# A change to a kernel

A Trainium2 kernel in raw Bass. Each change is traced through the code before it is run; then its result is given, and at the end why.

## The inputs

From the reference program:

~~~python
D_MODEL = 1024
BATCH = 1
SEQ = 2048
DEPTH = 2
GRID_W = 64
CTX_LEN = 256
N_MIXERS = 2
N_A = (DEPTH + 1) // 2
N_B = DEPTH // 2
N_HEADS = 8
NOPE_DIM = 128
ROPE_DIM = 64
V_DIM = 128
Q_LORA = 384
KV_LORA = 256
ATTN_W = N_HEADS * V_DIM
MLA_IN = Q_LORA + KV_LORA + ROPE_DIM + ATTN_W
ROPE_BASE = 10000.0
Q_BLOCK = 128
CONV_W = D_MODEL
CONV_K = 31
CONV_PAD = CONV_K // 2
EPS = 1e-6
kernel_name = "hybrid_mla_conformer_prefix_dit"
_drawn_inputs = setup_inputs
def setup_inputs(seed: int = 0) -> dict:
    key = jax.random.key(seed)
    ks = iter(jax.random.split(key, 32))
    f32 = jnp.float32
    def nrm(shape, scale):
        return jax.random.normal(next(ks), shape, f32) * scale
    d = D_MODEL
    return {
        "x": nrm((BATCH, SEQ, d), 1.0),
        "c": nrm((BATCH, d), 1.0),
        "ctx": nrm((BATCH, CTX_LEN, d), 1.0),
        "c_ctx": nrm((d,), 1.0),
        "w_mod": nrm((DEPTH, d, 3 * d), 0.3 * d ** -0.5),
        "b_mod": nrm((DEPTH, 3 * d), 0.01),
        "g_pre": 1.0 + nrm((DEPTH, d), 0.02),
        "g_post": 1.0 + nrm((DEPTH, d), 0.02),
        "mla_w_in": nrm((N_A, d, MLA_IN), d ** -0.5),
        "mla_g_q": 1.0 + nrm((N_A, Q_LORA), 0.02),
        "mla_w_uq": nrm((N_A, Q_LORA, N_HEADS * (NOPE_DIM + ROPE_DIM)), Q_LORA ** -0.5),
        "mla_g_kv": 1.0 + nrm((N_A, KV_LORA), 0.02),
        "mla_w_ukv": nrm((N_A, KV_LORA, N_HEADS * (NOPE_DIM + V_DIM)), KV_LORA ** -0.5),
        "mla_w_o": nrm((N_A, ATTN_W, d), ATTN_W ** -0.5),
        "cv_w_in": nrm((N_B, d, 3 * CONV_W), d ** -0.5),
        "cv_w_dw": nrm((N_B, CONV_K, 1, CONV_W), CONV_K ** -0.5),
        "cv_b_dw": nrm((N_B, CONV_W), 0.01),
        "cv_g_ln": 1.0 + nrm((N_B, CONV_W), 0.02),
        "cv_b_ln": nrm((N_B, CONV_W), 0.01),
        "cv_w_o": nrm((N_B, CONV_W, d), CONV_W ** -0.5),
    }
def setup_inputs(seed=0):
    import zlib
    import numpy as np
    out = dict(_drawn_inputs(seed))
    spreads = {}
    factors = {'ctx': 5.01,
     'c_ctx': 3.106,
     'b_mod': 3.262,
     'g_pre': 8.0,
     'g_post': 8.0,
     'mla_g_q': 8.0,
     'mla_g_kv': 8.0,
     'cv_b_dw': 46.778,
     'cv_g_ln': 35.909,
     'cv_b_ln': 64.0}
    for name, (base, spread) in spreads.items():
        noise = np.random.default_rng([zlib.crc32(name.encode()), seed]).standard_normal(out[name].shape)
        drawn = base * np.exp(spread * noise) if base else spread * noise
        out[name] = __import__('jax').numpy.asarray(drawn.astype(out[name].dtype))
    for name, factor in factors.items():
        out[name] = (out[name] * factor).astype(out[name].dtype)
    return out
~~~

## The kernel

This version passes the check below. Parts that the changes do not touch are left out, as marked.

~~~python
import itertools
from contextlib import ExitStack
import numpy as np
import concourse.bass as bass
from concourse import mybir
F32 = mybir.dt.float32
F32R = mybir.dt.float32r
ALU = mybir.AluOpType
ACT = mybir.ActivationFunctionType
AXX = mybir.AxisListType.X
P = 128
D = 1024
# ... lines 13 to 16 left out
NBLK = SEQ // BLK
# ... lines 18 to 27 left out
SCALE = (NOPE + ROPE) ** -0.5
NKT = TOK // P
NCHUNK = 5
MOD_TILES = 2 * 3 * KD
MOD_FIRST = 2 * KD
MOD_LATER = MOD_TILES - MOD_FIRST
def chunk(c):
    return slice(c * BLK, min((c + 1) * BLK, TOK))
class Chain:
    def __init__(self, eng, sem, base=0):
        self.eng, self.sem, self.base, self.n = eng, sem, base, 0
    def __call__(self, ins):
        self.n += 1
        ins.then_inc(self.sem, 1)
        self.eng.wait_ge(self.sem, self.base + self.n)
class Net:
    def __init__(self, nc, stack):
        self.nc, self.stack = nc, stack
    def sem(self, name):
        return self.nc.alloc_semaphore(name=name)
    def sems(self, name, n):
        return [self.sem(f"{name}{i}") for i in range(n)]
CW_HOME = 194560
HOMES = (0, 1, 3, 2)
FIRST_HOME = 110592
TAPPED = (0, 2, 4)
LOAD_AT = ((0, 8), (2, 8), (4, 9))
TURN_AT = ((2, 8), (4, 9), (6, 7))
SUM_AT = ((3, 1), (5, 1), (7, 0))
TAP_RUNS = (((0, 10), (2, 6)), ((2, 11), (4, 7)), ((4, 11), (6, 5)))
STEP_LIST = [(g, s) for g in range(KD) for s in range({6: 10, 7: 8}.get(g, 12))]
def spread(first, last):
    run = STEP_LIST[STEP_LIST.index(first):STEP_LIST.index(last) + 1]
    upto = [CONV_K * k // len(run) for k in range(len(run) + 1)]
    return [(*x, b - a) for x, a, b in zip(run, upto, upto[1:])]
TAP_STEPS = [x for run in TAP_RUNS for x in spread(*run)]
FIRST_BYTES = 16 * TOK + 40 * BLK
def placed(nc, name, shape, dtype, at):
    with ExitStack() as st:
        if at:
            st.enter_context(nc.sbuf_tensor("to_" + name, [P, at // 4], F32))
        return st.enter_context(nc.sbuf_tensor(name, shape, dtype))
def load_first(nc, net, sp, pieces):
    for x in pieces:
        if x < 2 * NCHUNK:
            dst, src, sem = ((net.kr_raw, net.kr, net.s_krin), (net.k_raw, net.kn[0], net.s_k1))[x // NCHUNK]
            sp.dma_start(dst[:, chunk(x % NCHUNK)], src[:, chunk(x % NCHUNK)]).then_inc(sem, 16)
        elif x == 2 * NCHUNK:
            sp.dma_start(net.qst[:, 0], net.qn[0, :, 0:BLK]).then_inc(net.s_q[0], 16)
        else:
            rows = slice((x - 2 * NCHUNK - 1) * ROPE, (x - 2 * NCHUNK) * ROPE)
            sp.dma_start(net.qrst[rows, 0], net.qr_heads[0, :, 0:BLK]).then_inc(net.s_q[0], 16)
def first_high(nc, net, act, step):
    if step == 0:
        act.wait_ge(net.s_krin, 16 * NCHUNK)
        nc.scalar.activation(net.krhi[:], net.kr_raw[:], ACT.Copy).then_inc(net.s_krhi, 1)
    if step == 1:
# ... lines 85 to 87 left out
    if step == 2:
# ... lines 89 to 91 left out
def first_low(nc, net, dve, step):
    if step == 0:
        dve.wait_ge(net.s_krhi, 1)
        nc.vector.tensor_tensor(net.krlo[:], net.kr_raw[:], net.krhi[:].bitcast(F32), ALU.subtract).then_inc(net.s_kr, 1)
    if step == 1:
# ... lines 97 to 100 left out
    if step == 2:
# ... lines 102 to 113 left out
    nc.vector.tensor_tensor(net.o_lo[:, p % 2], net.o_raw[:, p % 2], net.o_hi[:, p % 2].bitcast(F32),
                            ALU.subtract).then_inc(net.s_olo, 1)
def w_o0_high(nc, net, act, k):
    act.wait_ge(net.s_w0[k], 16)
    nc.scalar.activation(net.w0hi[:, k], net.w0raw[:, k], ACT.Copy).then_inc(net.s_w0hi, 1)
def w_o0_low(nc, net, dve, k):
    dve.wait_ge(net.s_w0hi, k + 1)
    nc.vector.tensor_tensor(net.w0lo[:, k], net.w0raw[:, k], net.w0hi[:, k].bitcast(F32),
                            ALU.subtract).then_inc(net.s_w0lo, 1)
def root_mean(nc, net, out, sums, n):
    return nc.scalar.activation(out, sums, ACT.Sqrt, scale=1.0 / n, bias=net.eps[:])
def split3(nc, out, whi, wlo, xhi, xlo, first, last):
    nc.tensor.matmul(out, whi, xhi, start=first, stop=False)
    nc.tensor.matmul(out, whi, xlo, start=False, stop=False)
    return nc.tensor.matmul(out, wlo, xhi, start=False, stop=last)
def scale_rows(nc, net, l, streams):
    scale = 3 * KD * l + KD
    return nc.vector.scalar_tensor_tensor(
        out=net.amul[:, l, :, 0:streams], in0=net.mod[:, scale:scale + KD, 0:streams], scalar=1.0,
        in1=net.gpre[:, l].unsqueeze(2).to_broadcast([P, KD, streams]), op0=ALU.add, op1=ALU.mult)
RAWS, GATES, QS, KEYS, VALS = (tuple(f"{n}{i}" for i in range(k)) for n, k in (("R", 6), ("G", 8), ("U", 6), ("K", 2), ("V", 2)))
CHUNKS = RAWS + GATES + QS + KEYS + VALS
FIRST = ("R3", "R4", "R0", "R1", "R2", "R5", "G0", "G1")
SLICES = tuple(f"S{k}" for k in range(KD))
ORDERS = [SLICES + tuple("G2 G3 G4 G5 K0 K1 V0 V1 U0 G6 U1 U2 U3 U4 G7 U5".split())]
ORDERS += [tuple("R3 R4 R5 R0 R1 R2 G0 G1 K0 G2 K1 G3 V0 G4 V1 U0 U1 U2 G5 U3 U4 G6 U5 G7".split())] * (NBLK - 2)
ORDERS += [tuple("R3 R4 R5 R0 R1 R2 G0 C3 C4 C5 G1 G2 K0 G3 K1 V0 V1 U0 U1 G4 U2 U3 G5 U4 U5 G6 G7".split())]
OPENING = {"rope_in": "S6", "cols": SLICES[1:] + ("G2",), "rows": SLICES[3:7], "x_root": "G3", "x_store": "G4", "x_spread": "G5",
           "scaled": ("K1", "V0", "V1", "G6", "U2", "U3", "U4", "G7"), "kv_sum": "G2", "kv_root": "G3", "kv_split": "G4",
           "q_sum": "G3", "q_root": "G4", "q_split": "K0", "k_rope": "G3"}
MIDDLE = {"rope_in": "R3", "cols": ("R3", "R4", "R5", "R0", "R1", "R2", "G0", "G1"), "rows": ("R3", "R4", "R5", "R0"),
          "x_root": "R1", "x_store": "R2", "x_spread": "G0", "scaled": ("G1", "K0", "G2", "K1", "G3", "V0", "G4", "V1"),
          "kv_sum": "R1", "kv_root": "R2", "kv_split": "G0", "q_sum": "G1", "q_root": "K0", "q_split": "G2", "k_rope": "G0"}
CLOSING = {**MIDDLE, "cols": (), "rows": (), "x_root": "", "x_store": "", "x_spread": "", "scaled": ("R3", "R4", "R5", "R0"),
           "q_sum": "C3", "q_root": "C4", "q_split": "C5"}
STEPS = [OPENING] + [MIDDLE] * (NBLK - 2) + [CLOSING]
CTX_COLS_AT, CTX_ROWS_AT = ("U3", "U4", "G6", "G7"), ("U1", "U2")
# ... lines 151 to 157 stand in the diff
    cols = [(net.x_cols, b * BLK, BLK) for b in range(NBLK)] + [(net.ctx_cols, 0, CTX)]
    LAST = NBLK - 1
    seq = [(t, n) for t in range(NBLK) for n in ORDERS[t]]
    NG = len(seq)
    start_of = [next(g for g, s in enumerate(seq) if s[0] == t) for t in range(NBLK)] + [NG]
    def outputs(t, name):
        kind, i = name[0], int(name[1])
        end = t == LAST
        if kind == "S":
            return [(n[0], int(n[1]), 0, BLK, False) for n in FIRST] if i == KD - 1 else []
        if kind in "RG":
            return [(kind, i, 0, BLK, False)]
        if kind == "C":
            return [("C", i, 0, CTX, True)]
        if kind == "U":
            return [("rope" if q < HEADS // 2 else "nope", q if q < HEADS // 2 else q - HEADS // 2, e, BLK, False)
                    for e, q in enumerate((2 * i, 2 * i + 1))]
        if kind == "K":
            return [("key", 4 * i + e, e, w, c) for w, c in ((BLK, False), (CTX, True))[:1 + end] for e in range(4)]
        return [("val", tt, i, BLK, c) for tiles, c in ((R, False), (CTX // P, True))[:1 + end] for tt in range(tiles)]
    outs = [outputs(*s) for s in seq]
    first_out = [sum(len(x) for x in outs[:g]) for g in range(NG + 1)]
    flat = [x for group in outs for x in group]
# ... lines 181 to 183 left out
    ob_of = [sum(in_ob[:o]) for o in range(len(flat))]
    roped = [sum(by_dve[:o]) + 0 for o in range(len(flat))]
    NOB, NROPES = sum(in_ob), sum(by_dve)
    def out_at(t, name):
        if t == 0 and name in FIRST:
            return first_out[KD - 1] + FIRST.index(name)
        return first_out[start_of[t] + ORDERS[t].index(name)]
    with nc.cleanup_on_exit(), ExitStack() as st:
        sb = lambda n, s, d=F32: st.enter_context(nc.sbuf_tensor("fr_" + n, s, d))
# ... lines 193 to 211 left out
        xhi, xlo = sb("xhi", [P, 5, BLK], F32R), sb("xlo", [P, 5, BLK], F32R)
        cond = [wmod2[:, 1], placed(nc, "fr_cond", [P, D], F32, 0)]
        chi, clo = sb("chi", [P, KKV, CTX], F32R), sb("clo", [P, KKV, CTX], F32R)
        cs = sb("cs", [P, 2, BLK])
        t2 = sb("t2", [P, BLK])
        rob = sb("rob", [P, 2, BLK])
        c_row = sb("c_row", [1, D])
        squared = [ob[:, 0:2], ob[:, 2:4], rs[:], rob[:]]
        msum = sb("msum", [P, MOD_FIRST, 2])
        sx, rx = sb("sx", [P, R]), sb("rx", [P, R])
        gq, gkv = sb("gq", [P, KQ]), sb("gkv", [P, KKV])
        wst2 = sb("w2", [P, D])
        ps = st.enter_context(nc.psum_tensor("fr_ps", [P, KD, BLK], F32))
        SUM = ps[:, 4:6]
        s_xc = net.sems("fr_x_cols_in", KD)
        s_mw, s_w = net.sems("fr_mod_in", MOD_FIRST), net.sems("fr_w_in", 3)
        s_st, s_rst = net.s_st, net.sems("fr_rstored", 2)
        s_c, s_again = net.sems("fr_c_in", 2), net.sems("fr_mod_again", 2)
        (s_small, s_gains, s_csilu, s_mdot, s_mod, s_amul, s_add, s_whi, s_wlo, s_ss, s_rt, s_rx, s_slice, s_h,
         s_hhi, s_hlo, s_out, s_eva, s_evd, s_sq, s_ssum, s_sum, s_root, s_rinv, s_xn, s_xhi, s_xlo, s_cs, s_rob,
         s_rope, s_kr, s_krot, s_const, s_xr, s_rxst, s_rxin, s_xsq, s_xadd, s_xroot, s_xinv) = (net.sem("fr_" + n) for n in (
             "small", "gains", "csilu", "mod_dot", "mod", "amul", "add", "whi", "wlo", "ss", "rt", "rx", "slice",
             "h", "hhi", "hlo", "out", "eva", "evd", "sq", "ssum", "sum", "root", "rinv", "xn", "xhi", "xlo", "cs_in",
# ... lines 235 to 241 stand in the diff
        def mod_weights(i):
            return net.mod_raw[:, i] if i < KD else wmod1[:, i - KD] if i < KD + MR else wmod2[:, 0]
        def after(t, name, names):
            p = ORDERS[t].index(name) - 1
            return p >= 0 and ORDERS[t][p] in names
        def w_slot(g):
            return wst2 if g % 3 == 2 else wst[:, g % 3]
        def width_of(name):
            return 2 * KQ * P if name[0] == "U" else D
        def norm_of(t, which):
            return 2 * t + (which == "q") if which != "c" else 2 * NBLK
        def width(b):
            return cols[b][2]
        def parts(which):
            return {"kv": (KQ, KKV, BLK), "q": (0, KQ, BLK), "c": (KQ, KKV, CTX)}[which]
        def done_parts(t, which):
            return 5 * t + (KKV if which == "q" else 0) if which != "c" else 5 * NBLK
        @block.sync
        def _(sp):
            def load_x(b, k):
                src, n, w = cols[b]
                if b:
                    sp.wait_ge(s_h, (b - 1) * KD + k + 1)
# ... lines 265 to 300 left out
            def stores(g):
                t, name = seq[g]
                cols = slice(t * BLK, (t + 1) * BLK)
                for o, (kind, i, e, w, ctx) in enumerate(outs[g], first_out[g]):
# ... lines 305 to 315 left out
                    b = ob_of[o] % 4
# ... lines 317 to 326 left out
            for g, (t, name) in enumerate(seq):
# ... lines 328 to 338 left out
                if t == 0 and name == "G7":
# ... lines 340 to 346 left out
                        sp.wait_ge(s_rope, 5 * t)
                    for i in range(2):
                        sp.dma_start(cs[:, i], net.rope_tab[i, :, t * BLK:(t + 1) * BLK]).then_inc(s_cs, 16)
                if name in at["cols"]:
                    load_x(t + 1, at["cols"].index(name))
                if name in at["rows"][:-1]:
                    load_rows(t + 1, at["rows"].index(name) + 1)
                if name == at["x_store"]:
                    store_roots(t + 1)
                if name == at["x_spread"]:
                    load_roots(t + 1)
                if name == "G5" and t + 2 <= LAST:
                    load_rows(t + 2, 0)
                if t == LAST - 1:
                    if name in CTX_COLS_AT:
                        for k in range(2):
                            load_x(t + 2, 2 * CTX_COLS_AT.index(name) + k)
                    if name in ("U0", "U1"):
                        load_rows(t + 2, int(name[1]))
                    if name == "U4":
                        store_roots(t + 2)
                    if name == "U5":
                        load_roots(t + 2)
                if g:
                    stores(g - 1)
                if t == LAST and name == "U0":
                    stored = ob_of[out_at(t, "G3")]
                    for k in range(4):
                        sp.wait_ge(s_st[k], 16 * len(range(k, stored, 4)))
                    for u in (5 * (t - 1), 5 * t):
                        sp.wait_ge(s_rst[u % 2], 16 * (u // 2 + 1))
                    sp.wait_ge(s_kr, 16)
                if t == LAST and name in FIRST_LOADS:
                    load_first(nc, net, sp, FIRST_LOADS[name])
            stores(NG - 1)
            net.front_stores = [16 * len(range(k, NOB, 4)) for k in range(4)]
            for k in range(2):
                sp.wait_ge(s_rst[k], 16 * len(range(k, NROPES + NBLK, 2)))
            sp.wait_ge(s_kr, 16)
        @block.tensor
        def _(pe):
            def block_sum():
                pe.wait_ge(s_c[0], 16)
                for half in range(2):
                    mm = nc.tensor.matmul(ps[:, half], net.ones[0:1, :], c_row[:, half * BLK:(half + 1) * BLK], start=True,
                                          stop=True)
                mm.then_inc(s_xroot, 1)
                pe.wait_ge(s_xadd, 3)
                nc.tensor.matmul(SUM[:, 0], net.ones[:], squared[0][:, 0], start=True, stop=False).then_inc(s_xroot, 1)
                pe.wait_ge(s_xadd, 4)
                nc.tensor.matmul(SUM[:, 0], net.ones[:], t2[:], start=False, stop=True).then_inc(s_xroot, 1)
            def first_slice(k, ws):
                w = lambda side, o: side[:, ws, o * P:(o + 1) * P]
# ... lines 400 to 435 left out
            for g, (t, name) in enumerate(seq):
# ... lines 437 to 443 left out
                for o, (kind, i, e, w, ctx) in enumerate(outs[g], first_out[g]):
# ... lines 445 to 450 left out
                        hb = 0 if ctx else hs
                        for k in range(KD):
                            if ctx and i == 3:
                                pe.wait_ge(s_hlo, NBLK * KD + k + 1)
                            if kind == "R" and i == 3:
                                pe.wait_ge(s_hlo, t * KD + k + 1)
                            c = slice(k * P, (k + 1) * P)
                            mm = split3(nc, out, whi[:, ws, c], wlo[:, ws, c], hhi[hb][:, k, 0:w], hlo[hb][:, k, 0:w],
                                        k == 0, k == KD - 1)
                    elif kind == "val":
                        n = slice(i * P, (i + 1) * P)
                        for k in range(KKV):
                            c = slice(k * BLK, (k + 1) * BLK)
                            a, b = (chi[:, k, n], clo[:, k, n]) if ctx else (xhi[:, KV0 + k, n], xlo[:, KV0 + k, n])
                            mm = split3(nc, out, a, b, whi[:, ws, c], wlo[:, ws, c], k == 0, k == KKV - 1)
                    else:
                        kc, x0 = (KKV, KV0) if kind == "key" else (KQ, 0)
                        for k in range(kc):
                            c = slice((e * kc + k) * P, (e * kc + k + 1) * P)
                            a, b = (chi[:, k], clo[:, k]) if ctx else (xhi[:, x0 + k], xlo[:, x0 + k])
                            mm = split3(nc, out, whi[:, ws, c], wlo[:, ws, c], a, b, k == 0, k == kc - 1)
                    mm.then_inc(s_out, 1)
                if name == STEPS[t]["kv_sum"]:
                    column_sum(t, "kv")
                if name == STEPS[t]["q_sum"]:
                    column_sum(t, "q")
                if t == LAST and name == "G1":
                    column_sum(t, "c")
        @block.scalar
        def _(act):
            def block_squares(r):
                act.wait_ge(s_xc[r], 16)
                nc.scalar.activation(squared[r], xc[:, 2 * r:2 * r + 2], ACT.Square).then_inc(s_xsq, 1)
            def squares(b, r):
                i = R * (b - 1) + r
                act.wait_ge(s_xr, 16 * (i + 1))
                nc.scalar.activation(xr[:], xr[:], ACT.Square, accum_out=sx[:, r:r + 1]).then_inc(s_ss, 1)
            def root_x(b):
                tiles = hid[b][2]
                act.wait_ge(s_ss, R * (b - 1) + tiles)
                if b > 1:
                    act.wait_ge(s_rxst, 16 * (b - 1))
                root_mean(nc, net, rx[:, 0:tiles], sx[:, 0:tiles], D).then_inc(s_rt, 1)
            def w_high(g):
                n = width_of(seq[g][1])
                act.wait_ge(s_w[g % 3], 16 * (g // 3 + 1))
                if 3 <= g < KD + 2:
                    act.wait_ge(s_slice, g - 2)
                elif g >= 3:
                    act.wait_ge(s_out, first_out[g - 2])
                nc.scalar.activation(whi[:, g % 3, 0:n], w_slot(g)[:, 0:n], ACT.Copy).then_inc(s_whi, 1)
            def hidden_high(b, k):
                s, n, w = hid[b][3], b * KD + k, width(b)
# ... lines 504 to 510 left out
            def square(t, which):
                x0, kc, w = parts(which)
                if which == "c":
                    act.wait_ge(s_eva, evicted[out_at(t, "C4")])
                    act.wait_ge(s_xlo, 5 * NBLK)
                    src = rawc[:, 0:KKV]
                else:
                    act.wait_ge(s_eva, evicted[out_at(t, "R4" if which == "kv" else "R2")])
# ... lines 519 to 553 left out
            for g, (t, name) in enumerate(seq):
# ... lines 555 to 561 left out
                if name == at["x_root"]:
                    root_x(t + 1)
                if t == LAST - 1:
                    if name in CTX_ROWS_AT:
                        squares(t + 2, CTX_ROWS_AT.index(name))
                    if name == "U4":
                        root_x(t + 2)
                if after(t, name, at["scaled"]):
                    k = at["scaled"].index(ORDERS[t][ORDERS[t].index(name) - 1])
                    for k in (2 * k, 2 * k + 1) if t == LAST else (k,):
                        hidden_high(t + 1, k)
                if name == "R0":
                    square(t, "kv")
                if name == at["kv_root"]:
                    root(t, "kv")
                if name == at["kv_split"]:
                    latent_high(t, "kv")
                if name == "G0":
                    square(t, "q")
                if name == at["q_root"]:
                    root(t, "q")
                if name == at["q_split"]:
                    latent_high(t, "q")
                if t == LAST:
                    if name == "G1":
                        square(t, "c")
                    if name == "G2":
                        root(t, "c")
                    if name == "K0":
                        latent_high(t, "c")
                if t == LAST and name in FIRST_AT:
                    first_high(nc, net, act, FIRST_AT.index(name))
                for o, (kind, i, e, w, ctx) in enumerate(outs[g], first_out[g]):
                    if by_dve[o]:
                        continue
                    act.wait_ge(s_out, o + 1)
                    if kind == "R":
                        if t:
                            act.wait_ge(s_xn, 5 * t)
                            if i == 5:
                                act.wait_ge(s_rope, 5 * (t - 1) + 1)
                        dst, func = raw[:, i], ACT.Copy
                    elif kind == "C":
                        dst, func = rawc[:, i - KQ], ACT.Copy
                    else:
                        b = ob_of[o]
                        if b >= 4:
                            act.wait_ge(s_st[b % 4], 16 * (b // 4))
                        dst, func = ob[:, b % 4, 0:w], ACT.Silu if kind == "G" else ACT.Copy
                    nc.scalar.activation(dst, ps[:, o if o < KD else o % 4, 0:w], func).then_inc(s_eva, 1)
                    if t == 0 and (kind, i) == ("R", 4):
                        square(t, "kv")
                    if t == 0 and (kind, i) == ("R", 2):
                        square(t, "q")
                if t == 0 and name == "G4":
                    act.wait_ge(s_c[1], 16)
                    nc.scalar.activation(cond[1][:], cond[1][:], ACT.Silu).then_inc(s_csilu, 1)
        @block.vector
        def _(dve):
# ... lines 621 to 745 left out
            for g, (t, name) in enumerate(seq):
# ... lines 747 to 758 left out
                if t == LAST - 1 and name == "U4":
                    inverse(t + 2)
                if t < LAST and name in at["scaled"]:
                    scaled(t + 1, at["scaled"].index(name))
                if after(t, name, at["scaled"]):
                    k = at["scaled"].index(ORDERS[t][ORDERS[t].index(name) - 1])
                    for k in (2 * k, 2 * k + 1) if t == LAST else (k,):
                        hidden_low(t + 1, k)
                if t == LAST and name in at["scaled"]:
                    for k in range(2):
                        scaled(t + 1, 2 * at["scaled"].index(name) + k)
                if name == ("S7" if t == 0 else "R0"):
                    square_sum(t, "kv")
                    if t == 0:
                        square_sum(t, "q")
                if name == at["kv_root"]:
                    latent_inverse(t, "kv")
                    latent_norm(t, "kv")
                if name == at["kv_split"]:
                    latent_low(t, "kv")
                if name == at["k_rope"]:
                    if t:
                        square_sum(t, "q")
                    dve.wait_ge(s_cs, 32 * (t + 1))
                    dve.wait_ge(s_eva, evicted[out_at(t, "R5")])
                    rotate(5 * t, raw[:, 5], s_krot)
                if name == at["q_root"]:
                    latent_inverse(t, "q")
                    latent_norm(t, "q")
                if name == at["q_split"]:
                    latent_low(t, "q")
                if t == LAST:
                    if name == "G1":
                        square_sum(t, "c")
                    if name == "G2":
                        latent_inverse(t, "c")
                        latent_norm(t, "c")
                    if name == "K0":
                        latent_low(t, "c")
                if t == LAST and name in FIRST_AT:
                    first_low(nc, net, dve, FIRST_AT.index(name))
                for o, (kind, i, e, w, ctx) in enumerate(outs[g], first_out[g]):
                    if by_dve[o]:
                        dve.wait_ge(s_out, o + 1)
                        rotate(roped[o] + t + 1, ps[:, o % 4], s_evd)
                if g in dot_at:
                    i = dot_at[g]
                    dve.wait_ge(s_csilu, 3)
                    dve.wait_ge(s_again[i % 2], 16 * (i // 2 + 1))
                    dot(i, 1, wmod2[:, i % 2])
# ... lines 809 to 815 stand in the diff
    first_pair = [sum(len(x) for x in PAIRS_AFTER[:i]) for i in range(QT)]
    assert sum(len(x) for x in PAIRS_AFTER) == NKT // 2
    KEARLY, KHIGH = 2, 3
    RING = 4
    WO = 256
    TB = WO // P
    NT = SEQ // P
    RB = BLK // P
    WO_HIGH, WO_LOW, POOL_LOW = 7, 2, 2
    with nc.cleanup_on_exit(), ExitStack() as st:
        to = lambda n, s, at: placed(nc, "ao_" + n, s, F32, at)
        whi, wlo, ohi, olo = net.w0hi, net.w0lo, net.o_hi, net.o_lo
        hb, x1b = to("hb", [P, 4, BLK], 49152), to("ob", [P, 2, D], 57344)
        gpd, ytmp = to("gp", [P, D], 65536), to("tmp", [P, D], 69632)
        xt, junk = to("x", [P, 4, D], 73728), to("junk", [P, D], 124928)
        ss, rr, sx, rx = (to(n, [P, NT], 90112 + 4 * NT * i) for i, n in enumerate(("ss", "rr", "sx", "rx")))
        xn = to("xn", [P, 2 * RB, D], 161792)
        hlast = net.h1raw[:, HOMES[NBLK - 1]]
        sb = lambda n, s, d=F32: st.enter_context(nc.sbuf_tensor("at_" + n, s, d))
        prob = sb("prob", [P, 2, QT, TOK])
        vhi, vlo = sb("vhi", [P, NKT, VDIM], F32R), sb("vlo", [P, NKT, VDIM], F32R)
        kst = sb("kst", [P, TOK])
        vst = sb("vst", [P, NKT, VDIM])
        sb("first", [P, FIRST_BYTES // 4])
# ... lines 840 to 854 left out
        ps = st.enter_context(nc.psum_tensor("at_ps", [P, 8, BLK], F32))
# ... lines 856 to 858 left out
        MCOL = TOK - (NCHUNK - 1) * BLK
        macc = S[:, NCHUNK - 1, MCOL:MCOL + MOD_LATER]
        assert MOD_LATER == HEADS * NBH
        s_q = net.s_q
        s_g = net.sems("at_g_in", 2)
        s_ogst = net.s_ogst
        s_wmod = net.sems("at_wmod_in", 2)
        s_mused, s_mprod, s_mstep, s_mod, s_amul, s_gp, s_gpT, s_row = (
            net.sem("at_" + n) for n in ("mod_used", "mod_prod", "mod_step", "mod", "amul", "gp", "gpt", "row"))
        s_k = net.sem("at_k_in")
        s_kr, s_khi, s_klo, s_qhi, s_qlo = net.s_kr, net.s_khi, net.s_klo, net.s_qhi, net.s_qlo
        (s_v, s_vhi, s_vlo, s_qk, s_mx, s_nmax, s_exp, s_rl, s_tr, s_hi, s_lo, s_mm, s_gden, s_og, s_recip, s_rlst,
         s_den) = (net.sem("at_" + n) for n in (
             "v_in", "vhi", "vlo", "qk", "mx", "nmax", "exp", "rl", "tr", "hi", "lo", "mm", "gden", "og", "recip",
             "recip_stored", "den_in"))
        VC = 3
        KPV = NKT // VC
        W_HIGH, O_HIGH = {1: 0, 3: 1, 5: 2, 9: 3, 11: 4, 13: 5, 15: 6}, 7
        s_x, s_st, s_hst = net.sems("ao_x_in", 4), net.sems("ao_stored", 2), net.sems("ao_h_stored", 4)
        s_wlo, s_olo, s_wlo_first, s_olo_first = net.s_w0lo, net.s_olo, net.sem("w_o0_low_first"), net.sem("og_low_first")
        (s_gpd, s_y, s_ss, s_rt, s_rs, s_tmp, s_x1, s_sx, s_rtx, s_rx, s_xn, s_To, s_hid,
         s_Tl) = (net.sem("ao_" + n) for n in (
             "gp", "y", "ss", "rt", "rs", "tmp", "x1", "sx", "rtx", "rx", "xn", "T", "h",
# ... lines 882 to 888 stand in the diff
            return (n + NKT * j) % RING
        def middle(i):
            return [range(2 * p, 2 * p + 2) for p in range(first_pair[i], first_pair[i] + len(PAIRS_AFTER[i]) - 1)]
        def tail(i):
            p = first_pair[i] + len(PAIRS_AFTER[i]) - 1
            return 2 * p, 2 * p + 1
        LB = NBLK - 1
        HK = KD // 2
        EARLY = HK + 1
        def turned(n, half):
            spot = 2 * n + half - (2 * RB + 1)
            t, i = spot // (2 * RB), spot % (2 * RB)
            return (t, range(2 * i, 2 * i + 2)) if 0 <= t < LB and i < KD // 2 else (t, range(0))
        def width(t):
            return BLK if t < LB else BLK - P
        def opening(h, j):
            return isinstance(h, int) and index(h, j) == 0
        def bank(h, j, i, c):
            if opening(h, j) and i % 2 and c < 3:
                return (T[:, 0], T[:, 1], O[:])[c]
            return S[:, c]
        def head1(t, h, *rest):
            return t[bass.ds(h, 1)] if not isinstance(h, int) else t[h:h + 1]
# ... lines 912 to 941 left out
        @block.sync
# ... lines 943 to 1030 left out
        @block.tensor
# ... lines 1032 to 1170 left out
        @block.scalar
# ... lines 1172 to 1312 left out
        @block.vector
# ... lines 1314 to 1464 left out
        @block.gpsimd
# ... lines 1466 to 1504 left out
def convolution(nc, net, hhi, hlo, z0, zs, qs):
    GROUPS = D // P
    CH = P // CCH
    BY_PE = tuple(g for g in range(GROUPS) if g not in TAPPED)
# ... lines 1509 to 1515 left out
    with nc.cleanup_on_exit(), ExitStack() as st:
        at_byte = lambda n, s, at, d=F32: placed(nc, "co_" + n, s, d, at)
        owlo, owhi = at_byte("wlo", [P, KD, D], 0, F32R), at_byte("whi", [P, KD, D], 65536, F32R)
        z = [at_byte("z%d" % i, [P, KD, W], at) for i, at in enumerate((209152, 114688))]
        gt = [at_byte("gt%d" % i, [P, KD, W], at) for i, at in enumerate((217472, 122880))]
        vhi = [at_byte("vhi%d" % i, [P, KD, W], at, F32R) for i, at in enumerate((138240, 98304))]
        vlo = [at_byte("vlo%d" % i, [P, KD, W], at, F32R) for i, at in enumerate((150528, 106496))]
        v = at_byte("v", [P, KD, W], 166912)
        same, pick = at_byte("same", [P, CCH, PHASES], CW_HOME), at_byte("pick", [P, PHASES, P], CW_HOME + 512)
        mean, m2, dev = (at_byte(n, [P, W], CW_HOME + 4608 + 1024 * i) for i, n in enumerate(("mean", "m2", "dev")))
        mu, rs = (at_byte(n, [P, 2, W], CW_HOME + 7680 + 2048 * i) for i, n in enumerate(("mu", "rs")))
        warm, ss, rr, gln, bln = (at_byte(n, [P, w], CW_HOME + 11776 + 32 * i) for i, (n, w) in enumerate((
            ("warm", 2), ("ss", 2), ("rr", 2), ("gln", KD), ("bln", KD))))
        xt, ob = at_byte("x", [P, 2, D], 32768), at_byte("ob", [P, 2, D], 53248)
        gp, tmp, junk = (at_byte(n, [P, D], 40960 + 4096 * i) for i, n in enumerate(("gp", "tmp", "junk")))
        ow_raw, phase = net.w1raw, net.phase
        sb = lambda n, s, d=F32: st.enter_context(nc.sbuf_tensor("ci_" + n, s, d))
# ... lines 1533 to 1551 left out
        ps = st.enter_context(nc.psum_tensor("ci_ps", [P, 8, BLK], F32))
# ... lines 1553 to 1579 left out
        block = st.enter_context(nc.Block())
        B, A, G, C = range(4)
# ... lines 1582 to 1590 left out
        TAIL = ((G, L - 1, 2), (G, L, 0), (C, L, 0), (C, L, 1), (G, L, 1), (C, L, 2), (C, L, 3), (C, L, 4), (G, L - 1, 3),
                (C, L, 5), (C, L, 6), (C, L, 7), (G, L, 2), (G, L, 3))
        order = []
        for g in range(GROUPS):
            for n in range(2 * NBLK):
                order.append((n % 2, g, n // 2))
                if g - 1 in BY_PE:
                    order.append((C, g - 1, n))
            if g < L:
                order += [(G, g, b) for b in range(NBLK if g < L - 1 else 2)]
        order += TAIL
        products = [x for x in order if x[0] != C]
        number = {x: n for n, x in enumerate(products)}
        stored = [x for x in products if x[0] != B]
        place = {x: n for n, x in enumerate(stored)}
        def pair(x):
            return x[1] * NBLK + x[2]
        def step(g, s):
            return (s % 2, g, s // 2) if s < 2 * NBLK else (G, g, s - 2 * NBLK)
        taps_at = {step(g, s): n for g, s, n in TAP_STEPS}
        first_tap, done = {}, 0
        for x in products:
            first_tap[x] = done
            done += taps_at.get(x, 0)
        assert done == N_TAP
        load_at = {step(*x): i for i, x in enumerate(LOAD_AT)}
        turned_at = {step(g, s + e): (i, e) for i, (g, s) in enumerate(TURN_AT) for e in range(2)}
        summed_at = {}
        for i, x in enumerate(SUM_AT):
            for q in range(CH):
                summed_at[products[number[step(*x)] + q]] = (i, q)
        reload_at = {products[number[x] - 1]: [(i, q)] + ([(i, 1)] if q == 0 else [])
                     for x, (i, q) in summed_at.items() if q != 1}
        gates = [x for x in products if x[0] == G]
        gate_no = {x: n for n, x in enumerate(gates)}
        w1_at = dict(zip(order[order.index((G, L, 1)) + 1:], range(KD)))
        assert len(w1_at) == KD
        sums = []
        for x in order:
            if x[0] == C:
                sums.append(x[1:])
            elif x in summed_at:
                i, q = summed_at[x]
                sums.append((TAPPED[i], q))
        at = {x: n for n, x in enumerate(sums)}
        assert len(at) == len(sums) == GROUPS * CH
        def parts_at(x):
            kind, g, b = x
            if kind == C:
                return [(g, b + 2)] if b + 2 < CH else []
            if kind == G and g in BY_PE:
                if g == L:
                    return [(g, 0), (g, 1)] if b == 0 else []
# ... lines 1644 to 1663 left out
        @block.sync
        def _(sp):
# ... lines 1666 to 1744 left out
            for x in order:
# ... lines 1746 to 1774 left out
                if x in turned_at:
                    i, e = turned_at[x]
# ... lines 1777 to 1795 left out
            for k in range(2):
                sp.wait_ge(s_ubst[k], 16 * len(stored) // 2)
# ... lines 1798 to 1815 left out
        @block.scalar
        def _(act):
# ... lines 1818 to 1881 left out
            def swish(b, only=None):
                if b:
                    act.wait_ge(s_vlo, before(b))
                for i, ks in enumerate(parts(b)):
# ... lines 1886 to 1891 left out
            def high(b, only=None):
                if b >= 2:
                    act.wait_ge(s_y, TB * (b - 1))
                for i, k in enumerate(parts(b)):
# ... lines 1896 to 1921 left out
            for x in order[:-2]:
# ... lines 1923 to 1949 left out
                if x in turned_at:
                    i, e = turned_at[x]
# ... lines 1952 to 1985 left out
        @block.vector
        def _(dve):
# ... lines 1988 to 2058 left out
            def centre(b, only=None):
                dve.wait_ge(s_mu, b + 1)
                dve.wait_ge(s_zin[b % 2], 32 * (b // 2 + 1))
                for i, k in enumerate(parts(b)):
# ... lines 2063 to 2074 left out
            def scale(b):
                for i, k in enumerate(parts(b)):
# ... lines 2077 to 2085 left out
            def low(b, only=None):
                for i, k in enumerate(parts(b)):
# ... lines 2088 to 2092 left out
            def residual(b, u, step=None):
                n = b * TB + u
                if step != "added":
# ... lines 2096 to 2100 left out
                if step == "scaled":
# ... lines 2102 to 2112 left out
            def first_part(step, i):
                ks = parts(0)[i]
                if step == "centre":
# ... lines 2116 to 2121 left out
                if step == "scale":
# ... lines 2123 to 2126 left out
                if step == "gate":
# ... lines 2128 to 2132 left out
                if step == "low":
# ... lines 2134 to 2235 left out
        @block.tensor
        def _(pe):
            def product(x):
                kind, g, b = x
                n, block = number[x], b if kind == G else block_of(b, g)
# ... lines 2241 to 2248 left out
                for k in range(KD):
                    if g == 0 and kind == B:
                        pe.wait_ge(s_hlo, (block + 1) % NBLK * KD + k + 1)
                    w = slot(g, kind)
                    mm = split3(nc, ps[:, n % 6], whi[:, w, k * P:(k + 1) * P], wlo[:, w, k * P:(k + 1) * P],
                                hhi[:, home(block), k], hlo[:, home(block), k], k == 0, k == KD - 1)
# ... lines 2255 to 2309 left out
            for b in range(1, NB):
                for u in range(TB):
# ... lines 2312 to 2315 left out
                    for h in range(2):
                        c = slice(h * BLK, (h + 1) * BLK)
                        for k in range(KD):
                            if u == 0 and h == 0:
                                for i, ks in enumerate(parts(b)):
# ... lines 2321 to 2327 left out
def build(nc, io, out):
    with ExitStack() as stack:
        net = Net(nc, stack)
        sb = lambda n, s, d=F32: stack.enter_context(nc.sbuf_tensor(n, s, d))
        scratch = lambda n, s: nc.dram_tensor(n, s, F32, kind="Internal").ap()
        net.x, net.ctx, net.c_cols, net.out = io["x"], io["ctx"], io["c_cols"], out
        net.w_first, net.x_first = io["w_first"], io["x_first"]
        net.x_cols, net.ctx_cols = io["x_cols"], io["ctx_cols"]
        net.w_mod, net.b_mod, net.g_pre, net.g_post = io["w_mod"], io["b_mod"], io["g_pre"], io["g_post"]
        net.c_rows, net.w_modr, net.w_front, net.g_q, net.g_kv = (
            io[n] for n in ("c_rows", "w_modr", "w_front", "g_q", "g_kv"))
        net.w_o0, net.cv_w_in, net.bands, net.b_dw = io["w_o0"], io["cv_w_in"], io["bands"], io["b_dw"]
        net.tap_w, net.tap_b = io["tap_w"], io["tap_b"]
        net.g_ln, net.b_ln, net.w_o1 = io["g_ln"], io["b_ln"], io["w_o1"]
        net.ident_in, net.phase_in, net.rope_tab = (io[n] for n in ("ident", "phase", "rope_tab"))
        net.x_roots = scratch("x_roots", [NBLK + 1, BLK])
        net.gate0 = scratch("silu_gate0", [HEADS, P, SEQ])
        net.qn = scratch("q_nope", [HEADS, P, SEQ])
        net.qr = scratch("q_rope", [HEADS // 2, P, SEQ])
        net.qr_heads = net.qr.rearrange("t (e p) n -> (t e) p n", e=2)
        net.kn = scratch("k_nope", [HEADS, P, TOK])
        net.kr = scratch("k_rope", [P, TOK])
        net.v = scratch("values", [NKT, P, HEADS * VDIM])
        net.og = scratch("attn_gated", [HEADS, P, SEQ])
        net.x1 = scratch("x1", [SEQ, D])
        net.h1 = scratch("h1", [KD, P, SEQ])
        net.u_phases = scratch("u_phases", [KD, P, PHASES, NCOL])
        net.u_rows = scratch("u_rows", [len(TAPPED), P, SEQ])
        net.u_chunks = net.u_phases.rearrange("g (q c) s n -> (g q) (c s) n", c=CCH)
        net.z_phases = scratch("z_phases", [KD, P, PHASES, NCOL])
        net.z_chunks = net.z_phases.rearrange("g (q c) s n -> (g q) (c s) n", c=CCH)
        net.gate1 = scratch("silu_gate1", [KD, P, PHASES, NCOL])
        net.rl_row = scratch("reciprocal_row", [1, BLK])
        net.gp_row = scratch("gate_rows", [2 * KD, P])
        net.gp_flat = net.gp_row.rearrange("(l k) p -> l (k p)", l=2)
        net.ident, net.ones = sb("ident", [P, P]), sb("ones", [P, P])
        net.eps = sb("eps", [P, 1])
        net.phase = sb("phase", [P, PHASES])
        net.s_wo1 = net.sems("w_o1_in", KD)
        net.s_cw = net.sems("cv_w_in", 3)
        net.s_w0, net.s_o = net.sems("w_o0_in", KD), net.sems("og_in", 2)
        net.s_w0hi, net.s_w0lo, net.s_ohi, net.s_olo = (net.sem(n) for n in ("w_o0_high", "w_o0_low", "og_high", "og_low"))
        net.s_st = net.sems("fr_stored", 4)
        net.s_q = net.sems("q_in", 2)
        net.s_k1, net.s_krin, net.s_krhi, net.s_kr, net.s_khi, net.s_klo, net.s_qhi, net.s_qlo = (net.sem(n) for n in (
            "first_k_in", "kr_in", "kr_high", "kr_low", "k_high", "k_low", "q_high", "q_low"))
        net.s_ogst, net.s_rowst = net.sems("og_stored", 2), net.sem("rows_stored")
        net.mod = sb("mod", [P, 6 * KD, 2])
        net.amul = sb("amul", [P, 2, KD, 2])
        net.cc = sb("c_silu", [P, KD, 2])
        net.bm = sb("b_mod", [P, MOD_TILES])
        net.gpre, net.gpost = sb("g_pre", [P, 2, KD]), sb("g_post", [P, 2, KD])
        held = NBLK * KD * BLK * 4
        net.w0hi, net.w0lo, net.w0raw = (placed(nc, n, [P, KD, D], d, at) for n, d, at in (
            ("w_o0_hi", F32R, 0), ("w_o0_lo", F32R, 92160), ("w_o0_raw", F32, 92160)))
        net.o_hi, net.o_lo, net.o_raw = (placed(nc, n, [P, 2, KD, NCOL], d, at) for n, d, at in (
            ("og_hi", F32R, 129024), ("og_lo", F32R, 145408), ("og_raw", F32, 145408)))
        net.khi, net.klo, net.krhi, net.krlo = (placed(nc, n, [P, TOK], F32R, FIRST_HOME + 4 * TOK * i)
                                                for i, n in enumerate(("at_khi", "at_klo", "at_krhi", "at_krlo")))
        net.mod_raw = placed(nc, "w_mod_raw", [P, KD, D], F32, 0)
        net.k_raw, net.kr_raw = (placed(nc, n, [P, TOK], F32, FIRST_HOME + 4 * TOK * i)
                                 for i, n in ((1, "k_raw"), (3, "kr_raw")))
        net.qst, net.qrst, net.qhi, net.qlo, net.qr_hl = (
            placed(nc, n, [P, 2, BLK], d, FIRST_HOME + 16 * TOK + 8 * BLK * i) for i, (n, d) in enumerate((
                ("at_qst", F32), ("at_qrst", F32), ("at_qhi", F32R), ("at_qlo", F32R), ("at_qr", F32R))))
        net.h1raw = placed(nc, "h1raw", [P, NBLK, KD, BLK], F32, 0)
        net.cw = placed(nc, "cv_w", [P, 3, D], F32, CW_HOME)
        net.w1raw = placed(nc, "w_o1_raw", [P, KD, D], F32, 0)
# ... lines 2396 to 2403 stand in the diff
    freqs = (1.0 / (np.float32(10000.0) ** (np.arange(0, half, 2, dtype=np.float32) / np.float32(half)))).astype(
        np.float32)
    pos = np.arange(SEQ)
    ang = [(p.astype(np.float32)[None, :] * freqs[:, None]).astype(np.float32) for p in (pos // GRID_W, pos % GRID_W)]
    tab = np.zeros((2, ROPE, TOK), np.float32)
    tab[0, :, SEQ:] = 1.0
    for a in range(2):
        for h in range(2):
            rows = slice(a * half + h * half // 2, a * half + (h + 1) * half // 2)
            tab[0, rows, :SEQ], tab[1, rows, :SEQ] = np.cos(ang[a]), (2 * h - 1) * np.sin(ang[a])
    phase = (np.arange(P)[:, None] % PHASES == np.arange(PHASES)[None, :]).astype(np.float32)
    return {"rope_tab": np.tile(tab, (1, 2, 1)), "phase": phase, "ident": np.eye(P, dtype=np.float32)}
def layout(i):
    a = {k: np.asarray(v) for k, v in i.items()}
    tiles = lambda w: w.reshape(w.shape[0] // P, P, -1, P).transpose(2, 1, 0, 3)
    cols = lambda w: w.reshape(-1, P).T
    out = {"x": a["x"][0], "ctx": a["ctx"][0]}
    out["x_cols"], out["ctx_cols"] = (out[n].T.reshape(KD, P, -1) for n in ("x", "ctx"))
    out["c_cols"] = np.stack([cols(a["c"][0]), cols(a["c_ctx"])], axis=2)
    out["w_mod"] = np.concatenate([tiles(a["w_mod"][l]) for l in range(2)])
    out["b_mod"] = cols(a["b_mod"].reshape(-1))
    out["g_pre"], out["g_post"] = (a[n].reshape(2, KD, P).transpose(2, 0, 1) for n in ("g_pre", "g_post"))
    out["c_rows"] = np.stack([a["c"][0], a["c_ctx"]])
# ... lines 2427 to 2436 left out
    front_w[CHUNKS.index("U0"):CHUNKS.index("K0"), :, :2 * QL] = w
    w = a["mla_w_ukv"][0].reshape(KVL, HEADS, NOPE + VDIM)
    keys = tiles(w[:, :, :NOPE].reshape(KVL, -1)).reshape(len(KEYS), 4, P, KVL)
    front_w[CHUNKS.index("K0"):CHUNKS.index("V0")] = keys.transpose(0, 2, 1, 3).reshape(len(KEYS), P, D)
    vals = w[:, :, NOPE:].reshape(KKV, P, len(VALS), BLK)
    front_w[CHUNKS.index("V0"):] = vals.transpose(2, 1, 0, 3).reshape(len(VALS), P, D)
# ... lines 2443 to 2477 left out
~~~

## The check

Each version is built for the chip and then run in the instruction-level simulator with its race detector on. The run must end, and the outputs must be finite and agree with the reference within bounds. A version can fail by a data race, a semaphore race, a deadlock, NaN or inf, wrong values, a read of memory that it has not written, or a refusal by the build. The simulator fills memory that was never written with NaN and refuses most reads of bytes that still belong to an earlier tile. The race detector takes semaphore waits and drains, with what follows from them, as order. Queue order serves between TensorE's matmuls and transposes, except in the row-tile case below; on another engine it does not order a compute instruction's write after an earlier compute instruction's read, whatever the distance. It also counts as data races, when nothing orders them, two engines on one PSUM bank and 32-partition quadrant, reads included; two matmuls from different row tiles of one tiling mode into one bank and quadrant; and two Pool instructions in which different Q7 cores both read or both write the same 16 partitions, the cores being counted from each operand's start partition. A wait on an engine's compute instruction covers its earlier compute instructions. Most reads of SBUF or PSUM bytes last written under another tensor's name are refused, padding included.

## Change 1, to the kernel above

~~~diff
--- before.py
+++ after.py
@@ -151,7 +151,7 @@
 FIRST_LOADS = {"U0": (0, 1), "U1": (2, 3), "G4": (4, 5, 6), "U2": (7, 8), "U3": (9, 10, 11, 12)}
 FIRST_AT = ("G5", "U5", "G6")
 SHUFFLE = [(i + ROPE // 4) % (ROPE // 2) for i in range(ROPE // 2)]
-def front(nc, net):
+def front(nc, net, block):
     R = BLK // P
     MR = 7
     hid = [(net.x, b * BLK, R, 0) for b in range(NBLK)] + [(net.ctx, 0, CTX // P, 1)]
@@ -235,7 +235,6 @@
              "rob", "rope", "kr_stored", "kr_read", "const", "x_rows_in", "x_roots_stored", "x_roots_in",
              "x_squared", "x_added", "x_root", "x_inverse"))
         mod, amul, cc = net.mod, net.amul, net.cc
-        block = st.enter_context(nc.Block())
         SMALL = 3 * 16
         KV0 = KQ
         dot_at = {start_of[1] + 3 * i: i for i in range(MOD_FIRST)}
@@ -809,7 +808,7 @@
                     if i == MOD_FIRST - 1:
                         dve.wait_ge(s_mdot, 2 * MOD_FIRST)
                         modulation(1, slice(0, KD), KD + 1)
-def attention(nc, net):
+def attention(nc, net, block):
     QT = BLK // P
     NBH = SEQ // BLK
     PAIRS_AFTER = ((1, 2, NCHUNK - 1),) + ((1, NCHUNK - 1),) * (QT - 1)
@@ -882,7 +881,6 @@
              "T_last"))
         mod, amul = net.mod, net.amul
         GP_AT, GPT_AT, GPT_AFTER = 11, 15, 6
-        block = st.enter_context(nc.Block())
         def index(h, j):
             return h * NBH + j
         def ring(j, n):
@@ -2396,8 +2394,9 @@
         hlo, hhi = (placed(nc, n, [P, NBLK, KD, BLK], F32R, at) for n, at in (("h1lo", 0), ("h1hi", held)))
         z0, zs, qs = (placed(nc, n, [P, NCOL], F32, 2 * held + i * 4 * NCOL)
                       for i, n in enumerate(("z_first", "z_sum", "z_square_sum")))
-        front(nc, net)
-        attention(nc, net)
+        with nc.Block() as block:
+            front(nc, net, block)
+            attention(nc, net, block)
         convolution(nc, net, hhi, hlo, z0, zs, qs)
 def constants():
     half = ROPE // 2
~~~

### Trace

1. The hunks, in order.
   - `front(nc, net, block)`: the signature takes a block.
   - `front` loses `block = st.enter_context(nc.Block())`. The boundary that ended inside `front`'s ExitStack goes, before `fr_ps` and the `fr_` tensors are released.
   - `attention(nc, net, block)`: the signature.
   - `attention` loses its own `nc.Block()`.
   - `build` opens one `nc.Block()` around both calls. `convolution` keeps its own. No wait, semaphore, shape or address is changed.

2. Names. `block` is a parameter in both functions before `@block.sync`, `@block.tensor` and the others use it. In `front` no earlier use is printed. In `convolution` the local `block` is untouched. No NameError follows.

3. Lifetimes. Is any allocation moved? `fr_ps` and the `fr_` tensors are still freed when `front`'s stack exits, and `at_ps` is entered afterwards. The space peak is unchanged. `at_ps` is `[P, 8, BLK]` float32, which is 8 banks of 2 KiB, and `fr_ps` is `[P, KD, BLK]` with KD = 8, also all 8 banks. The two occupy the same PSUM, and the same holds for SBUF regions such as `fr_cond` and `placed` regions at byte 0. Only order separates the two phases now.

4. Which order was lost? Before, each engine left `front`'s block before any entered `attention`'s. Now each engine runs from `front`'s list straight into `attention`'s, held only by explicit waits. `nc.cleanup_on_exit()` of `front` now also exits with the shared block still open. What it emits is not printed, so nothing is rested on it.

5. What do `front`'s last evictions read? With NBLK = 4, outputs per block at t = 0, 1, 2 are: R 6, G 8, K 8, V 8, U 12 = 42. At t = 3 the context adds C 3, keys 8, values 2·2 = 4, giving 57. The total is 126 + 57 = 183. The order at t = 3 ends `U5 G6 G7`, so G6 is o = 181 in bank 181 % 4 = 1, and G7 is o = 182 in bank 2. ScalarE waits `act.wait_ge(s_out, o + 1)` = 183, then reads `ps[:, o if o < KD else o % 4, 0:w]` with Silu and raises `s_eva`.

6. Does TensorE wait for that last read inside `front`? Its final action in the loop is `mm.then_inc(s_out, 1)` for o = 182. The printed column sums at t = 3 come at MIDDLE/CLOSING `kv_sum`, `C3` and `G1`, all earlier than G7. `front` prints no wait of TensorE on the final `s_eva`. A wait for reuse of a bank concerns an older output, since the last has no successor in `front`.

7. What does TensorE write next? `bank(h, j, i, c)` gives the opening `S[:, c]` for c = 0..4 and, for odd i with c < 3, `(T[:, 0], T[:, 1], O[:])[c]`. Five plus two plus one are all eight banks of `at_ps`, so bank 2 is among the opening writes wherever S begins.

8. Could the operand semaphores stand in for the boundary? The opening operands are prepared in `front`: `if t == LAST and name in FIRST_AT: first_high(...)` with `FIRST_AT = ("G5", "U5", "G6")`. The last preparation on ScalarE is at G6 and stands before even G6's eviction, so before G7's. VectorE's `first_low` is likewise at G6 and G7 is not a VectorE output. Thus `s_khi`, `s_klo`, `s_qhi`, `s_qlo`, `s_kr` can all be up while the Silu of bank 2 is still reading. They cover ScalarE's earlier instructions only, never the later one. This does not close the suspicion. TensorE's opening waits (inside lines 1032 to 1170) are left out, but they were written for a block whose predecessor had ended, and `s_eva` is local to `front`.

9. Does the sync queue repair it? `front`'s sync ends with `stores(NG - 1)`, and `s_rst` and `s_kr` waits. Those hold sync only, and TensorE's first scores use operands already loaded through `load_first`. The Trainium skill says engines run in parallel and meet only through semaphores, and that TensorE and ScalarE on one bank and quadrant at once raise a collision, reads included.

10. SBUF, briefly. ScalarE and VectorE in `attention` write `prob`, `vhi`, `vlo` and similar, over former `fr_` space. TensorE's last G7 matmuls read `whi`, `wlo`, `hhi`, `hlo`. ScalarE's own later work waits on `at_` semaphores raised after TensorE's new scores, so some of these are ordered by TensorE completion. The `vst` and `kst` loads follow sync's final waits. These are weaker candidates.

11. Weighing. The strongest fault is the missing order between ScalarE's read of bank 2 (or bank 1) at the end of `front` and TensorE's opening score matmuls in `attention`. It needs no unlucky timing for a detector that goes by waits. Next come semaphores cleaned up while the block is open, which could show as a semaphore race, or a builder objection to it. The forecast is a data race, met at the seam of the two phases.

Verdict before the run: it fails with a data race (chance of passing: 8 in 100).

### Result

The version failed with a semaphore race.

~~~text
SemaphoreRace: SP (I-52) increments semaphore 142:fr_x_cols_in0 from 0 to 16 but is not ordered after Pool (I-5458), which cleared it: on hardware the increment may land before that and be discarded.
~~~

## Why change 1 failed

Another version passed the same check. Against the failing version (the hunks that bear on the fault; 7 others are left out):

~~~diff
--- before.py
+++ after.py
@@ -147,11 +147,11 @@
 CLOSING = {**MIDDLE, "cols": (), "rows": (), "x_root": "", "x_store": "", "x_spread": "", "scaled": ("R3", "R4", "R5", "R0"),
            "q_sum": "C3", "q_root": "C4", "q_split": "C5"}
 STEPS = [OPENING] + [MIDDLE] * (NBLK - 2) + [CLOSING]
-CTX_COLS_AT, CTX_ROWS_AT = ("U3", "U4", "G6", "G7"), ("U1", "U2")
+CTX_COLS_AT, CTX_ROWS_AT = ("U3", "U4", "G6", "G7"), ("U1", "G5")
 FIRST_LOADS = {"U0": (0, 1), "U1": (2, 3), "G4": (4, 5, 6), "U2": (7, 8), "U3": (9, 10, 11, 12)}
 FIRST_AT = ("G5", "U5", "G6")
 SHUFFLE = [(i + ROPE // 4) % (ROPE // 2) for i in range(ROPE // 2)]
-def front(nc, net, block):
+def front(nc, net):
     R = BLK // P
     MR = 7
     hid = [(net.x, b * BLK, R, 0) for b in range(NBLK)] + [(net.ctx, 0, CTX // P, 1)]
@@ -235,6 +235,7 @@
              "rob", "rope", "kr_stored", "kr_read", "const", "x_rows_in", "x_roots_stored", "x_roots_in",
              "x_squared", "x_added", "x_root", "x_inverse"))
         mod, amul, cc = net.mod, net.amul, net.cc
+        block = st.enter_context(nc.Block())
         SMALL = 3 * 16
         KV0 = KQ
         dot_at = {start_of[1] + 3 * i: i for i in range(MOD_FIRST)}
@@ -808,7 +809,7 @@
                     if i == MOD_FIRST - 1:
                         dve.wait_ge(s_mdot, 2 * MOD_FIRST)
                         modulation(1, slice(0, KD), KD + 1)
-def attention(nc, net, block):
+def attention(nc, net):
     QT = BLK // P
     NBH = SEQ // BLK
     PAIRS_AFTER = ((1, 2, NCHUNK - 1),) + ((1, NCHUNK - 1),) * (QT - 1)
@@ -881,6 +882,7 @@
              "T_last"))
         mod, amul = net.mod, net.amul
         GP_AT, GPT_AT, GPT_AFTER = 11, 15, 6
+        block = st.enter_context(nc.Block())
         def index(h, j):
             return h * NBH + j
         def ring(j, n):
@@ -2394,9 +2396,8 @@
         hlo, hhi = (placed(nc, n, [P, NBLK, KD, BLK], F32R, at) for n, at in (("h1lo", 0), ("h1hi", held)))
         z0, zs, qs = (placed(nc, n, [P, NCOL], F32, 2 * held + i * 4 * NCOL)
                       for i, n in enumerate(("z_first", "z_sum", "z_square_sum")))
-        with nc.Block() as block:
-            front(nc, net, block)
-            attention(nc, net, block)
+        front(nc, net)
+        attention(nc, net)
         convolution(nc, net, hhi, hlo, z0, zs, qs)
 def constants():
     half = ROPE // 2
~~~

The rule comes from the message: an increment must be ordered against a clear of its semaphore. In the passing kernel `with nc.cleanup_on_exit(), ExitStack() as st:` encloses `block = st.enter_context(nc.Block())`. Python leaves the stack first, so `front`'s block closes before the cleanup clears its semaphores.

The change moves the block to `with nc.Block() as block:` around both calls. `front`'s cleanup now exits while that block is still open, with no block end between the SP body and the clear. The message names the pair: Pool I-5458 cleared `fr_x_cols_in0`, and SP I-52 then raised it from 0 to 16. The value 0 before the increment fits a clear that ran early, but a first increment would start from 0 in any case. Likely Pool had nothing in `front` to hold it back, since no `@block.gpsimd` is printed there; how the builder places the clear is not printed.

The repair restores both inner blocks and the plain calls in `build`. That puts the block end back before the clear, which cures the fault. The one other hunk shown moves a context row step from `U2` to `G5` and has no visible bearing; seven more hunks are not printed.

A chip could be harmed too. The Trainium skill (the architecture overview) says the engines run in parallel and synchronise only through semaphores. The message warns that the increment may be discarded, which would leave a wait such as `act.wait_ge(s_xc[r], 16)` short; this was not run on a chip.

The trace in hindsight. Step 4 went wrong. It saw that `nc.cleanup_on_exit()` "now also exits with the shared block still open" and then dropped it: "What it emits is not printed, so nothing is rested on it." The printed nesting already showed the block closing before the cleanup in the passing code and after it in the change. The name and the forecast's own option about clears pointed to semaphores cleared without order. Step 11 mentions it, ranked second.

Step 1's "No wait" changed is true of the explicit waits, and the same step names the boundary that goes; what the trace did not ask is what else that boundary ordered, namely the clear after the increments. Step 11's "needs no unlucky timing" overstated the PSUM race, because TensorE's opening waits are not shown; step 8 argued from what they "were written for". The counts of step 5 (42, 57, 183, banks 1 and 2) recount correctly. That PSUM race was never reached by the run and stays unconfirmed; the passing version has separate blocks, so the seam it needs is absent.

To carry over. When a block's scope is widened past a context that frees or clears semaphores on exit, compare the exit order of the contexts before and after, and ask what orders the clear against every increment in the block still open.
